# A change to a kernel

A Trainium2 kernel in raw Bass. Each change is traced through the code before it is run; then its result is given, and at the end why.

## The inputs

From the reference program:

~~~python
D_MODEL = 1024
BATCH = 1
SEQ = 512
DEPTH = 1
N_MIXERS = 2
RMS_EPS = 1e-6
DN_HEAD_DIM = 128
DN_HEADS = D_MODEL // DN_HEAD_DIM
DN_WIDTH = DN_HEADS * DN_HEAD_DIM
DN_CONV = 4
DN_CHUNK = 64
DN_IN = 4 * DN_WIDTH + 2 * DN_HEADS
SWA_HEAD_DIM = 64
SWA_HEADS = D_MODEL // SWA_HEAD_DIM
SWA_KV_HEADS = SWA_HEADS // 8
SWA_GROUP = SWA_HEADS // SWA_KV_HEADS
SWA_QKV = (SWA_HEADS + 2 * SWA_KV_HEADS) * SWA_HEAD_DIM
WINDOW = 128
SWA_BLOCK = WINDOW
NUM_BUCKETS = 32
MAX_DISTANCE = 128
D_FF = 4 * D_MODEL
N_DN_LAYERS = (DEPTH + N_MIXERS - 1) // N_MIXERS
N_SWA_LAYERS = DEPTH // N_MIXERS
NSA_HEADS = 8
NSA_KV_GROUPS = 2
NSA_HPG = NSA_HEADS // NSA_KV_GROUPS
NSA_HEAD_DIM = 64
NSA_WIDTH = NSA_HEADS * NSA_HEAD_DIM
NSA_KV_WIDTH = NSA_KV_GROUPS * NSA_HEAD_DIM
CMP_BLOCK = 32
CMP_STRIDE = 16
CMP_HIDDEN = 128
SLC_BLOCK = 64
SLC_TOPK = 16
WINDOW_2 = 512
N_BRANCH = 3
FORCED_SCORE = 1.0e4
MLA_HEADS = 8
MLA_NOPE_DIM = 64
MLA_ROPE_DIM = 32
MLA_V_DIM = 64
Q_BLOCK = 128
def setup_inputs(seed=0):
    out = dict(first_inputs(seed))
    for name, value in second_inputs(seed + 1).items():
        if name != "x":
            out[name + "_2"] = value
    return out
def setup_inputs(seed=0):
    import zlib
    import numpy as np
    out = dict(_drawn_inputs(seed))
    spreads = {}
    factors = {'norm_mix': 2.87,
     'norm_mlp': 3.322,
     'norm_final': 3.005,
     'dn_norm_w': 4.762,
     'ada_b_2': 8.0,
     'norm_g_2': 8.0,
     'cmp_pos_2': 8.0,
     'cmp_k_w1_2': 7.184,
     'cmp_k_w2_2': 6.742,
     'q_norm_g_2': 8.0,
     'w_q_up_2': 3.256,
     'kv_norm_g_2': 8.0,
     'final_norm_g_2': 2.818}
    for name, (base, spread) in spreads.items():
        noise = np.random.default_rng([zlib.crc32(name.encode()), seed]).standard_normal(out[name].shape)
        drawn = base * np.exp(spread * noise) if base else spread * noise
        out[name] = __import__('jax').numpy.asarray(drawn.astype(out[name].dtype))
    for name, factor in factors.items():
        out[name] = (out[name] * factor).astype(out[name].dtype)
    return out
~~~

## The kernel

This version passes the check below. Parts that the changes do not touch are left out, as marked.

~~~python
from contextlib import ExitStack
import numpy as np
import concourse.bass as bass
from concourse import mybir
P = 128
D = 1024
T = 512
KT = D // P
CH = T // P
H = 8
FF = 4 * D
QUARTERS = FF // D
EPS = 1e-6
F_INV, F_Q, F_R, F_W, F_C0, F_C = 7, 4, 4, 11, 6, 4
RING = 4
NEG = -1e30
BA_LEAD = 96
# ... lines 18 to 20 left out
U_TWO = U_MLP + 2 * KT * QUARTERS
QH, DK = 8, 64
MN, MR = 64, 32
MD = MN + MR
CMP_BLOCK, CMP_STRIDE, CMP_HID = 32, 16, 128
# ... lines 26 to 35 left out
TWO = ["kc", "vc", "gate", "vs", "vw", "q0", "q1", "q2", "q3", "ks", "kw", "cq0", "cq1", "ckv", "kr"]
# ... lines 37 to 43 left out
LEVELS = [1, 2, 4, 8, 16, 32, 64]
NL = len(LEVELS)
def side_by_side(parts):
    cols, at, blocks = {}, 0, []
    for name, block in parts.items():
        cols[name] = (at, at + block.shape[1])
# ... lines 50 to 52 left out
def shape_constants():
# ... lines 54 to 63 left out
    parts["eps"] = np.tile(np.array([[EPS, 4 * EPS]]), (P, 1))
    return side_by_side(parts)
def shape_constants_2():
# ... lines 67 to 80 left out
    for name, first, width in (("freq", 0, 64), ("freq_m", 64, 32)):
        half = width // 2
        inv = np.float32(10000.0) ** (-np.arange(half, dtype=np.float32) / np.float32(half))
# ... lines 84 to 90 stand in the diff
    VEC_AT[_name] = NVEC
    NVEC += _rows
def build(nc, A, out, const_cols, const2_cols):
# ... lines 94 to 96 left out
    with ctx:
# ... lines 98 to 100 left out
        def sb(name, shape, dt=F32):
            o = place[0]
            place[0] += ((int(np.prod(shape[1:])) * 4 + 31) // 32) * 32
            return at(name, shape, dt, o)
        def sem(name):
            return ctx.enter_context(nc.semaphore(name))
        xT = sb("xT", [P, KT, T])
        hhi = sb("hhi", [P, KT, T], F32R)
        hlo = sb("hlo", [P, KT, T], F32R)
        stage = sb("stage", [P, RING, KT, P])
        whi = sb("whi", [P, RING, KT, P], F32R)
# ... lines 112 to 114 left out
        const = sb("const", [P, nconst])
        K = {n: const[:, a:b] for n, (a, b) in const_cols.items()}
# ... lines 117 to 119 left out
        V = {n: vec[:, VEC_AT[n]:VEC_AT[n] + r] for n, r in VEC_ROWS.items()}
# ... lines 121 to 131 left out
        qT = [sb(f"qT{b}", [P, T]) for b in range(2)]
        kT = [sb(f"kT{b}", [P, T]) for b in range(2)]
        vT = sb("vT", [P, T])
        zs = sb("zs", [P, T])
        acc = sb("acc", [P, T])
# ... lines 137 to 142 left out
        cols = [sb(f"cols{b}", [P, 12, CH]) for b in range(2)]
# ... lines 144 to 235 left out
        y = sb("y", [P, CH, D])
        assert place[0] <= small
# ... lines 238 to 247 stand in the diff
        dtb = sb("dtb", [P, 2, H])
        assert place[0] <= scratch
# ... lines 250 to 256 stand in the diff
            mod_c mod_in mod_done c2_in pos_in cpos_in w2_in wv_in act_steps dve_steps pool_steps pe_steps
            e_sq e_add z_th z_done xa_done q_staged at_s at_max at_neg at_exp at_t at_tev at_o at_inv
            at_coef at_done p_ps p_ev p_rot p_cos p_sin p_q w_ps w_ev mlp_relu mlp_f mlp_hi mlp_lo v_ps v_ev
# ... lines 260 to 265 stand in the diff
        STEPS = {
            "pe": ["modulation", "square sums", "positions turned"]
                  + ["aux gate", "aux vs", "aux vw", "aux q0", "hidden k", "aux q1", "aux q2", "hidden v", "aux q3",
                     "aux ks", "second layer", "aux kw", "rotate kc", "block scores", "sum cq", "aux kr", "sum ckv",
# ... lines 270 to 308 left out
        def known(x, v):
            return isinstance(x, int) and x == v
        w_in_T = A["dn_w_in"][0].rearrange("(k p) c -> p k c", p=P)
# ... lines 312 to 314 left out
        FN = 4 * D
        BA_N = BA_LEAD + 16
# ... lines 317 to 339 left out
            return 2 + i % 3
        block = ctx.enter_context(nc.Block())
# ... lines 342 to 350 stand in the diff
                    src = src.rearrange("a c -> (a c)")
                sp.dma_start(rows[VEC_AT[name]:VEC_AT[name] + r, 0, :],
                             src.rearrange("(r p) -> r p", p=P)).then_inc(s["vec_in"], 16)
            for tap in range(4):
                sp.dma_start(rows[tap * 24:(tap + 1) * 24, 1, :],
# ... lines 356 to 368 stand in the diff
                    load(h * 4 + 4 + j, j, w_in_T[:, :, bass.ds((h + ahead) * P + sec * D, P)])
            load(DN_UNITS - 1, (DN_UNITS - 1) % RING, w_in_T[:, :, 3 * D + 7 * P:4 * D])
            for m in range(KT):
                load(U_OUT + m, (U_OUT + m) % RING, w_out_T[:, :, m * P:(m + 1) * P])
            sp.wait_ge(s["w_used"], U_OUT + 1)
            ada_T = A["ada_w_2"][0].rearrange("(k p) c -> p k c", p=P)
            def mod_rows(kk):
                sp.wait_ge(s["mod_done"], kk * 3 + 3)
# ... lines 377 to 389 left out
            for a, name in enumerate(TWO):
                n = U_TWO + a
                if name[0] == "q":
                    m = int(name[1])
                    sp.wait_ge(s["w_lo"], n - RING + 1)
                    for half in range(2):
                        c = m * DK + half * 4 * DK
                        sp.dma_start(stage[:, n % RING, :, half * DK:(half + 1) * DK], w_in2_T[:, :, c:c + DK])\
                            .then_inc(w_in[n % RING], 16)
# ... lines 399 to 401 left out
                if a == RING - 1:
                    sp.wait_ge(s["w_used"], U_TWO)
                    sp.dma_start(const2[:, :], A["consts2"]).then_inc(s["c2_in"], 16)
                    sp.dma_start(pos_i[:, :], A["positions_2"].broadcast_to([P, T])).then_inc(s["pos_in"], 16)
                    for half in range(2):
                        sp.dma_start(cpos[0:CMP_BLOCK, half * DK:(half + 1) * DK], A["cmp_pos_2"][0]).then_inc(s["cpos_in"], 16)
                    for n, name in enumerate(("k", "k", "v")):
                        sp.dma_start(w2c[:, n], A[f"cmp_{name}_w2_2"][0]).then_inc(s["w2_in"], 16)
                if a == 6:
                    after(sp, "dve", f"x normed {KT - 1}")
                    for w, name1 in enumerate(("k", "v")):
                        for half in range(2):
                            sp.dma_start(w1[w][half * DK:(half + 1) * DK],
                                         A[f"cmp_{name1}_w1_2"][0].rearrange("(l d) h -> d l h", d=DK)).then_inc(w1_in[w], 16)
# ... lines 416 to 421 left out
            sp.dma_start(wv[:, :, :], kv_up[:, :, MN:]).then_inc(s["wv_in"], 16)
            def latent_weights(h, par, wait=True):
                if wait:
                    sp.wait_ge(s["p_ps"], h - 1)
                sp.dma_start(wq[:, par], q_up[bass.ds(h, 1)].rearrange("h p k c -> p (h k) c")).then_inc(wq_in[par], 16)
                sp.dma_start(wk[:, par], k_up[bass.ds(h, 1), :, 0:MN].rearrange("h r c -> r (h c)")).then_inc(wq_in[par], 16)
# ... lines 428 to 441 left out
            for half in range(2):
                after(sp, "act", f"out rows {half * 4 + 3}")
                for c in range(CH):
                    sp.dma_start(out[c * P:(c + 1) * P, half * 512:(half + 1) * 512],
                                 y[:, c, half * 512:(half + 1) * 512]).then_inc(s["out_done"], 16)
            sp.wait_ge(s["out_done"], 16 * 2 * CH)
        @block.scalar
        def _(act):
            def split_hi(n, slot, cols=P, halves=0, ks=KT):
                if isinstance(n, int) and n >= U_TWO + TWO.index("q0"):
                    halves = 16
                act.wait_ge(w_in[slot], (n - slot) * (16 // RING) + 16 + halves)
# ... lines 454 to 488 stand in the diff
                act.activation(th[:, :], acc[:, :], ACT.Tanh, scale=0.5).then_inc(s["tanh"], 1)
            def squares(h, w, src):
                act.wait_ge(s["seq_ready"], h * 3 + w + 1)
# ... lines 492 to 506 stand in the diff
            act.activation(gtmp[:, 0], batok[:, :, 0:H], ACT.Tanh, scale=0.5).then_inc(s["gate_act"], 1)
            act.wait_ge(s["gate_dve"], 2)
# ... lines 509 to 521 stand in the diff
                    act.wait_ge(s["attn_ready"], h) if w else act.wait_ge(s["low_ready"], h * 4)
                act.activation((dec, decT)[w][:, :, :], ps[:, 4 + w, :].rearrange("p (c i) -> p c i", c=CH), ACT.Exp)\
                    .then_inc(s["dexp"], 1)
            def norm_roots(h, col):
                act.wait_ge(s["norm_dve"], h * 5 + 2)
                act.activation(col[:, 2:4, :], col[:, 0:2, :], ACT.Sqrt).then_inc(s["norm_act"], 1)
# ... lines 528 to 531 left out
            def out_hi(h):
                act.wait_ge(s["g_f"], h + 1)
                act.activation(ahi[0][:, bass.ds(h, 1), :], gf[:, :].unsqueeze(1), ACT.Copy).then_inc(s["g_hi"], 1)
            def level(h, li):
# ... lines 536 to 538 left out
                lv = LEVELS[li]
# ... lines 540 to 542 left out
            def head(h, par, last):
# ... lines 544 to 565 left out
                for c in range(CH):
                    act.wait_ge(s["v_ps"], h * 4 + c + 1)
                    act.activation(vnew[:, c, :], ps[:, 3, 0:P], ACT.Copy).then_inc(s["v_ev"], 1)
                    if c:
# ... lines 570 to 572 left out
                        act.activation(o1[:, :], ps[:, 3, P:2 * P], ACT.Copy,
                                       scale=gates[:, bass.ds(h, 1), 1, c]).then_inc(s["o1_ev"], 1)
# ... lines 575 to 588 left out
                act.wait_ge(s["w_used"], zn + 1)
                act.activation(th[:, :], ps[:, 0, :], ACT.Tanh, scale=0.5).then_inc(s["ztanh"], 1)
                if last:
                    split_hi(DN_UNITS + 3, (DN_UNITS + 3) % RING)
# ... lines 593 to 599 stand in the diff
                head(j * 2 + 2, 0, False)
            head(H - 1, 1, True)
            out_root(H - 1, cols[1])
# ... lines 603 to 620 stand in the diff
                def hidden_hi(m):
                    act.wait_ge(s["mlp_f"], q * KT + m + 1)
                    act.activation(ahi[par][:, m], af[:, m % 2], ACT.Copy).then_inc(s["mlp_hi"], 1)
                for m in range(KT):
                    act.wait_ge(s["w_used"], n0 + m + 1)
# ... lines 626 to 649 left out
            for a, name in enumerate(TWO):
                act.wait_ge(s["w_used"], U_TWO + a + 1)
                src = ps[:, (U_TWO + a) % 2, :]
                if name in ("kc", "vc"):
                    dst = (kcT, vcT)[a][:, :]
                elif name[0] == "c":
                    dst = cn[:, a - TWO.index("cq0")]
                else:
# ... lines 658 to 660 left out
                    dst = raw[:, x % 3]
# ... lines 662 to 689 left out
            def soft(i, n, exp_scale, keys, bank):
# ... lines 691 to 694 left out
                act.activation(prob[:, i % 2, 0:keys], ps[:, bank, 0:keys], ACT.Exp, scale=exp_scale,
                               bias=aneg[:, i % 2:i % 2 + 1], accum_out=asum[:, i % 2:i % 2 + 1]).then_inc(s["at_exp"], 1)
# ... lines 697 to 708 left out
            with act.Fori(0, 2) as j:
# ... lines 710 to 713 left out
                def between(i):
                    if i % 8 == 1 and i > 1:
# ... lines 716 to 719 left out
                        act.activation(zth[:, :], ps[:, u % 2, :], ACT.Tanh, scale=0.5).then_inc(s["z_th"], 1)
# ... lines 721 to 729 left out
            with act.Fori(0, 2) as j:
                def projected(hh):
# ... lines 732 to 735 left out
                    act.activation(km[0:MN, hh % 2], ps[0:MN, turn_bank("k", hh), :], ACT.Copy).then_inc(s["p_ev"], 1)
# ... lines 737 to 754 left out
            done(act.activation(ors[:, :], ps[:, 2, :], ACT.Sqrt, bias=K["eps"][:, 0:1]), "out root")
            for k in range(KT):
                after(act, "pe", f"back {k}")
                done(act.activation(y[:, :, k * P:(k + 1) * P], ps[:, 4 + k % 2, :].rearrange("p (c i) -> p c i", c=CH),
                                    ACT.Copy), f"out rows {k}")
# ... lines 760 to 781 stand in the diff
                else:
                    pool.wait_ge(s["dps"], h * 2 + w)
                pool.tensor_tensor(gd[:, :, :], bc_mid(K[("after", "upto")[w]], CH), bc(gcol[:, :], P), ALU.mult)\
# ... lines 785 to 800 left out
            def head(h, par, last):
# ... lines 802 to 805 left out
                if not last:
# ... lines 807 to 810 left out
                    split_lo(h * 4 + 9, 1)
                    split_lo(h * 4 + 10, 2)
                else:
                    split_lo(DN_UNITS + 3, (DN_UNITS + 3) % RING)
# ... lines 815 to 820 stand in the diff
                head(j * 2 + 2, 0, False)
            head(H - 1, 1, True)
# ... lines 823 to 829 stand in the diff
                for m in range(KT):
                    split_lo(n0 + RING + m, (U_MLP + m) % RING)
                    pool.wait_ge(s["mlp_hi"], q * KT + m + 1)
                    pool.tensor_tensor(alo[par][:, m], af[:, m % 2], ahi[par][:, m], ALU.subtract)\
# ... lines 834 to 864 left out
            with pool.Fori(0, 2) as j:
                for hh in range(4):
# ... lines 867 to 871 left out
                    if hh:
                        split_lo(j * 4 + U_OUT2 + RING + hh - 1, hh - 1, ks=KH)
                split_lo(j * 4 + U_OUT2 + RING + 3, 3, ks=KH)
            for k in range(KH, KT):
                mix_low(k)
            for m in range(KT - RING):
# ... lines 878 to 914 stand in the diff
                .then_inc(s["ba_col"], 1)
# ... lines 916 to 926 left out
            dve.scalar_tensor_tensor(out=glog[:, :, :], in0=gtmp[:, 3], scalar=-1.0, in1=bc_mid(dtb[:, 1, :], CH),
# ... lines 928 to 934 stand in the diff
                dve.wait_ge(s["ss_ps"], h + 1)
                dve.tensor_scalar(col[:, 0:2, :], ps[:, 4, 0:8].rearrange("p (w c) -> p w c", w=2), 4 * EPS, None,
                                  ALU.add).then_inc(s["norm_dve"], 1)
                dve.wait_ge(s["norm_dve"], h * 5 + 1)
                dve.reciprocal(col[:, 0:2, :], col[:, 0:2, :]).then_inc(s["norm_dve"], 1)
# ... lines 940 to 952 left out
            def level(h, li, invT):
                lv = LEVELS[li]
# ... lines 955 to 958 left out
                dve.tensor_tensor(odd, odd, r[:, 0], ALU.subtract).then_inc(s["inv_ready"], 1)
                if li < NL - 1:
                    dve.tensor_tensor(even, even, r[:, 1], ALU.subtract).then_inc(s["inv_ready"], 1)
# ... lines 962 to 970 left out
            def out_scale(h, col):
                dve.wait_ge(s["o_act"], h + 1)
                dve.reciprocal(col[:, 10, :], col[:, 9, :]).then_inc(s["o_stat"], 1)
# ... lines 974 to 994 left out
            def head(h, par, last):
# ... lines 996 to 998 left out
                dve.tensor_tensor(inv[:, :, :], bc_mid(K["ident"], CH), lev[:, 0], ALU.subtract)\
                    .then_inc(s["inv_ready"], 1)
                dve.wait_ge(s["inv_ps"], h + 1)
                dve.tensor_tensor(invT[:, :, :], bc_mid(K["ident"], CH),
                                  ps[:, 4, :].rearrange("p (c i) -> p c i", c=CH), ALU.subtract)\
# ... lines 1004 to 1069 left out
                if not last:
                    norms(h + 1, cols[1 - par])
                    lower(h + 1, cols[1 - par])
                dve.wait_ge(s["ztanh"], h + 1)
                if not first:
                    dve.wait_ge(s["g_f"], h)
                dve.scalar_tensor_tensor(out=zs[:, :], in0=th[:, :], scalar=1.0, in1=ps[:, 0, :],
# ... lines 1077 to 1082 stand in the diff
            with dve.Fori(0, H // 2 - 1) as j:
                head(j * 2 + 1, 1, False)
                head(j * 2 + 2, 0, False)
            head(H - 1, 1, True)
            out_stats(H - 1, cols[1])
# ... lines 1088 to 1090 left out
            for m in range(KT):
                dve.wait_ge(s["w_used"], U_OUT + m + 1)
                dve.tensor_tensor(xT[:, m], xT[:, m], ps[:, (U_OUT + m) % 2, :], ALU.add).then_inc(s["res"], 1)
                if m == 0:
                    dve.wait_ge(s["mod_c"], 1)
                    dve.scalar_tensor_tensor(out=cact[:, :], in0=cact[:, :], scalar=1.0, in1=V["c_2"],
# ... lines 1097 to 1108 stand in the diff
                if j == 0:
                    dve.wait_ge(s["mod_c"], 2)
                    dve.wait_ge(s["mod_in"], kk * 16 + 16)
                dve.wait_ge(s["mod_done"], kk * 3 + j + 1)
                cut = slice(j * D, (j + 1) * D)
                dve.scalar_tensor_tensor(out=mod_acc[:, cut], in0=mod_w[:, cut], scalar=cact[:, bass.ds(kk, 1)],
                                         in1=mod_acc[:, cut], op0=ALU.mult, op1=ALU.add).then_inc(s["mod_done"], 1)
            def quarter(q, par):
# ... lines 1117 to 1124 left out
                for m in range(KT):
                    dve.wait_ge(s["w_used"], n0 + KT + m + 1)
                    dve.tensor_tensor(xT[:, m], xT[:, m], ps[:, (U_MLP + m) % 2, :], ALU.add).then_inc(s["res"], 1)
# ... lines 1128 to 1145 left out
            done(dve.scalar_tensor_tensor(out=mod[:, 3 * KT:4 * KT], in0=mod[:, KT:2 * KT], scalar=1.0, in1=V["norm_g_2"],
                                          op0=ALU.add, op1=ALU.mult), "mod gain 1")
            after(dve, "dve", "mod gain 1")
            done(dve.tensor_tensor(mod[:, 3 * KT:4 * KT], mod[:, 3 * KT:4 * KT], V["norm_final"], ALU.mult), "mod gain 2")
# ... lines 1150 to 1172 left out
                done(dve.scalar_tensor_tensor(out=xT[:, k], in0=xT[:, k], scalar=V["norm_final"][:, k:k + 1],
                                              in1=rr1[:, :], op0=ALU.mult, op1=ALU.mult), f"x normed {k}")
            dve.wait_ge(s["c2_in"], 16)
            dve.tensor_copy(identb[:, :], K["ident"])
# ... lines 1177 to 1201 left out
            def window(w, src):
# ... lines 1203 to 1205 left out
                for g in range(2):
                    for half in range(2):
                        r, cut = slice(g * DK, (g + 1) * DK), slice(half * CMP_STRIDE, (half + 1) * CMP_STRIDE)
# ... lines 1209 to 1364 left out
            with dve.Fori(0, 2) as j:
# ... lines 1366 to 1374 left out
                def between_m(i):
                    if i % 4 == 2 and i < 12:
                        rotate(i // 4 + 1)
                    if i % 4 == 1 and i < 16:
                        u = i // 4
                        dve.wait_ge(s["w_used"], j * 4 + U_OUT2 + u + 1)
# ... lines 1381 to 1391 left out
            for m in range(KT):
                dve.wait_ge(s["w_used"], U_OUT2 + KT + m + 1)
# ... lines 1394 to 1401 left out
                done(dve.scalar_tensor_tensor(out=onorm[:, k % 2], in0=xT[:, k], scalar=V["final_norm_g_2"][:, k:k + 1],
                                              in1=orr[:, :], op0=ALU.mult, op1=ALU.mult), f"y {k}")
        @block.tensor
        def _(pe):
            def unit_parts(n, slot, hi, lo, width=P, ready=None, ks=range(KT)):
                pe.wait_ge(s["w_lo"], n + 1)
                bank = ps[0:width, slot % 2, :]
                todo = [(k, w, x) for k in ks for w, x in ((whi, hi), (whi, lo), (wlo, hi))]
                for i, (k, w, x) in enumerate(todo):
                    if ready is not None and i % 3 == 0:
                        ready(k)
                    mm = pe.matmul(bank, w[:, slot, k - ks[0], 0:width], x[:, k], start=(i == 0), stop=(i == len(todo) - 1))
                    if i == len(todo) - 1:
                        mm.then_inc(s["w_used"], 1)
                    yield
# ... lines 1417 to 1450 stand in the diff
                mm = pe.matmul(ps[:, 4, 32 * n:32 * n + 32], K[m], g2, start=True, stop=True)
            mm.then_inc(s["gate_ps"], 1)
            def chunk(t, c):
                return t[:, c * P:(c + 1) * P]
            def decay_sums(h, w):
                pe.wait_ge(s["dz_in"], h * 2 + w + 1)
                if w == 0:
                    pe.wait_ge(s["gate_ready"], 4) if known(h, 0) else pe.wait_ge(s["inv_ready"], h * 13)
# ... lines 1459 to 1488 left out
            def head(h, par, last):
# ... lines 1490 to 1502 left out
                stream = fillers()
# ... lines 1504 to 1514 left out
                for li in range(1, NL):
                    lv = LEVELS[li]
                    pe.wait_ge(s["lev_ready"], h * 7 + li + 1)
                    pe.wait_ge(s["inv_ready"], h * 13 + 2 * li)
                    def half(t, odd):
# ... lines 1520 to 1582 left out
                    if c < 3:
                        fill(F_C)
# ... lines 1585 to 1592 stand in the diff
                head(j * 2 + 1, 1, False)
# ... lines 1594 to 1601 stand in the diff
            for m in range(KT):
                if m >= 2:
                    pe.wait_ge(s["res"], m - 1)
# ... lines 1605 to 1618 stand in the diff
                    unit(n0 + KT + m, (U_MLP + m) % RING, ahi[par], alo[par],
                         ready=(lambda k: pe.wait_ge(s["mlp_lo"], q * KT + k + 1)) if m == 0 else None)
# ... lines 1621 to 1631 left out
            def aux(name):
# ... lines 1633 to 1638 left out
                bank, src = ps[:, 2 + x % 2, :], raw[:, x % 3]
# ... lines 1640 to 1788 left out
            with pe.Fori(0, 2) as j:
                def out_units():
                    for u in range(4):
                        if u >= 2:
                            pe.wait_ge(s["xa_done"], j * 4 + u - 1)
                        yield from unit_parts(j * 4 + U_OUT2 + u, u, hhi, hlo, ks=range(KH),
                                              ready=(lambda k: after(pe, "pool", f"mix low {k}")) if u == 0 else None)
# ... lines 1796 to 1826 left out
                stream = out_units()
# ... lines 1828 to 1844 left out
            for m in range(KT):
                if m >= 2:
                    after(pe, "dve", f"x {m - 2}")
                unit(U_OUT2 + KT + m, m % RING, hhi, hlo, ks=range(KH, KT),
                     ready=(lambda k: after(pe, "pool", f"mix low {k}")) if m == 0 else None)
# ... lines 1850 to 1866 left out
def kernel(**inputs):
# ... lines 1868 to 1870 left out
    arrays, A = {}, {}
    def give(name, a):
        arrays[name] = a
        A[name] = nc.dram_tensor(name, a.shape, mybir.dt.from_np(a.dtype), kind="ExternalInput").ap()
    for name in _INS:
        give(name, np.ascontiguousarray(inputs[name]))
    consts, cols = shape_constants()
# ... lines 1878 to 1884 left out
~~~

## The check

Each version is built for the chip and then run in the instruction-level simulator with its race detector on. The run must end, and the outputs must be finite and agree with the reference within bounds. A version can fail by a data race, a semaphore race, a deadlock, NaN or inf, wrong values, a read of memory that it has not written, or a refusal by the build. The simulator fills memory that was never written with NaN and refuses most reads of bytes that still belong to an earlier tile.

## Change 1, to the kernel above

~~~diff
--- before.py
+++ after.py
@@ -84,7 +84,7 @@
         f = np.array([inv[(p - first) % width % half] if first <= p < (P if first == 0 else 96) else 0.0 for p in range(P)])
         parts[name] = f[:, None]
     return side_by_side(parts)
-VEC_ROWS = {"norm_mix": KT, "norm_mlp": KT, "norm_final": KT, "norm_g_2": KT, "final_norm_g_2": KT,
+VEC_ROWS = {"norm_mlp": KT, "norm_final": KT, "norm_g_2": KT, "final_norm_g_2": KT,
             "ada_b_2": 3 * KT, "q_norm_g_2": 2, "kv_norm_g_2": 1, "dn_norm_w": 1, "c_2": KT}
 VEC_AT, NVEC = {}, 0
 for _name, _rows in VEC_ROWS.items():
@@ -238,10 +238,11 @@
         place[0] = act_at
         xn = sb("xn", [P, CH, D])
         rows = sb("rows", [P, 2, P])
-        sqn = sb("sqn", [P, 2, T])
-        rs = sb("rs", [P, T])
-        rr = sb("rr", [P, T])
-        hf = sb("hf", [P, 2, T])
+        gbc = sb("gbc", [P, D])
+        xr = sb("xr", [P, 2, D])
+        epsc, rootc = sb("epsc", [P, 1]), sb("rootc", [P, 1])
+        msq = sb("msq", [P, CH])
+        rtok = sb("rtok", [P, 2, CH])
         ba = sb("ba", [P, T])
         batok = sb("batok", [P, CH, 16])
         gtmp = sb("gtmp", [P, 4, CH, H])
@@ -250,7 +251,7 @@
         ps = ctx.enter_context(nc.psum_tensor("ps", [P, 8, T], F32))
         U = [ps[:, 0, :], ps[:, 1, :]]
         s = {}
-        for name in """const_in x_in vec_in vec_tr vec_col xtr xev out_done w_hi w_lo w_used n_sq n_stat n_sqrt n_rstd
+        for name in """ident_in const_in gbc_in ba_hi eps_set x_sq x_rms x_inv x_nrm h_tr h_hi h_lo xev_d xev_a vec_in vec_tr vec_col xtr out_done w_hi w_lo w_used n_sq n_stat n_sqrt n_rstd
             n_h n_hi n_lo ba_ev ba_tr ba_col gate_in gate_act gate_dve gate_ps gate_ready half_ready conv0
             conv1 tanh seq_ready ztanh z_ready dz_in g_col dps dexp dmask sqs ss_ps norm_dve norm_act kk_ps
             kn_ps low_ready attn_ready kside lev_ready inv_ps inv_ready q_zero q_ps q_ev r_ps vn_ps vb_ready
@@ -260,6 +261,7 @@
             st_ps st_ready o_ps o1_ps o1_ev o_ready o_stat o_act o_scaled o_tr g_f g_hi g_lo res""".split():
             s[name] = sem(name)
         w_in = [sem(f"w_in{r}") for r in range(RING)]
+        x_in = [sem(f"x_in{c}") for c in range(CH)]
         w1_in = [sem(f"w1_in{b}") for b in range(2)]
         wq_in = [sem(f"wq_in{b}") for b in range(2)]
         tiles = range(KT)
@@ -342,9 +344,13 @@
         @block.sync
         def _(sp):
             for c in range(CH):
-                sp.dma_start(xn[:, c, :], A["x"][0, c * P:(c + 1) * P, :]).then_inc(s["x_in"], 16)
-                if c == 0:
-                    sp.dma_start(const[:, :], A["consts"]).then_inc(s["const_in"], 16)
+                sp.dma_start(xn[:, c, :], A["x"][0, c * P:(c + 1) * P, :]).then_inc(x_in[c], 16)
+            def load(n, slot, src, cols=P, ks=KT):
+                if not isinstance(n, int) or n >= RING:
+                    sp.wait_ge(s["w_lo"], n - RING + 1)
+                sp.dma_start(stage[:, slot, 0:ks, 0:cols], src).then_inc(w_in[slot], 16)
+            load(0, 0, w_in_T[:, :, FN - BA_LEAD:FN + 16], BA_N)
+            load(1, 1, w_in_T[:, :, 0:P])
             for name, r in VEC_ROWS.items():
                 src = A[name]
                 if len(src.shape) == 2:
@@ -356,13 +362,8 @@
                              A["dn_conv_w"][0, tap].rearrange("(r p) -> r p", p=P)).then_inc(s["vec_in"], 16)
             sp.dma_start(dtb[:, 0, :], A["dn_dt_bias"].broadcast_to([P, H])).then_inc(s["gate_in"], 16)
             sp.dma_start(dtb[:, 1, :], A["dn_a_log"].broadcast_to([P, H])).then_inc(s["gate_in"], 16)
-            def load(n, slot, src, cols=P, ks=KT):
-                if not isinstance(n, int) or n >= RING:
-                    sp.wait_ge(s["w_lo"], n - RING + 1)
-                sp.dma_start(stage[:, slot, 0:ks, 0:cols], src).then_inc(w_in[slot], 16)
-            load(0, 0, w_in_T[:, :, 0:P])
-            load(1, 1, w_in_T[:, :, D:D + P])
-            load(2, 2, w_in_T[:, :, FN - BA_LEAD:FN + 16], BA_N)
+            sp.dma_start(const[:, P:], A["consts"][:, P:]).then_inc(s["const_in"], 16)
+            load(2, 2, w_in_T[:, :, D:D + P])
             load(3, 3, w_in_T[:, :, 2 * D:2 * D + P])
             with sp.Fori(0, H - 1) as h:
                 for j, (sec, ahead) in enumerate(((Q, 1), (KK_, 1), (ZZ, 0), (VV, 1))):
@@ -454,35 +455,30 @@
                 if not isinstance(n, int) or n >= RING:
                     act.wait_ge(s["w_used"], n - RING + 1)
                 act.activation(whi[:, slot, 0:ks, 0:cols], stage[:, slot, 0:ks, 0:cols], ACT.Copy).then_inc(s["w_hi"], 1)
-            def norm_squares(m, k):
-                if m * KT + k >= 2:
-                    act.wait_ge(s["n_stat"], m * KT + k - 1)
-                act.activation(sqn[:, k % 2], xT[:, k], ACT.Square).then_inc(s["n_sq"], 1)
-            def norm_rest(m):
-                act.wait_ge(s["n_stat"], (m + 1) * KT)
-                act.activation(rs[:, :], ps[:, 2, :], ACT.Sqrt, bias=K["eps"][:, 0:1]).then_inc(s["n_sqrt"], 1)
-            def norm_hi(m):
-                for k in range(KT):
-                    act.wait_ge(s["n_h"], m * KT + k + 1)
-                    act.activation(hhi[:, k], hf[:, k % 2], ACT.Copy).then_inc(s["n_hi"], 1)
-            act.wait_ge(s["const_in"], 16)
-            for k in range(KT):
-                act.wait_ge(s["xtr"], k + 1)
-                act.activation(xT[:, k], ps[:, 3 + k % 4, :], ACT.Copy).then_inc(s["xev"], 1)
-                act.wait_ge(s["xev"], k + 1)
-                norm_squares(0, k)
-            norm_rest(0)
-            split_hi(0, 0)
-            split_hi(1, 1)
-            split_hi(2, 2, BA_N)
-            norm_hi(0)
-            split_hi(3, 3)
+            act.dma_start(const[:, 0:P], A["consts"][:, 0:P]).then_inc(s["ident_in"], 16)
+            act.dma_start(gbc[:, :], A["norm_mix"].broadcast_to([P, D])).then_inc(s["gbc_in"], 16)
+            act.wait_ge(s["eps_set"], 1)
+            act.activation(rootc[:, :], epsc[:, :], ACT.Sqrt)
+            for c in range(CH):
+                act.wait_ge(x_in[c], 16)
+                act.activation(ps[:, 6:8, :], xn[:, c, :].rearrange("p (b n) -> p b n", b=2), ACT.Square,
+                               scale=float(D) ** -0.5, accum_out=msq[:, c:c + 1]).then_inc(s["x_sq"], 1)
+                act.wait_ge(s["x_sq"], c + 1)
+                act.activation(rtok[:, 0, c:c + 1], msq[:, c:c + 1], ACT.Sqrt, bias=epsc[:, :]).then_inc(s["x_rms"], 1)
+            for f in range(2 * CH):
+                c, half = f // 2, f % 2
+                act.wait_ge(s["h_tr"], f + 1)
+                act.activation(hhi[:, half * 4:half * 4 + 4, c * P:(c + 1) * P],
+                               ps[:, 2 + f % 4, :].rearrange("p (k i) -> p k i", k=4), ACT.Copy).then_inc(s["h_hi"], 1)
+            for n in range(1, 4):
+                split_hi(n, n)
             def tap0(h, seq):
                 u = h * 3 + seq
-                act.wait_ge(s["w_used"], h * 4 + (0, 1, 3)[seq] + 1)
+                early = known(h, 0) and seq < 2
+                act.wait_ge(s["w_used"], h * 4 + (0, 1, 3)[seq] + (2 if early else 1))
                 if not known(u, 0):
                     act.wait_ge(s["seq_ready"], u)
-                act.activation(acc[:, :], ps[:, (0, 1, 1)[seq], :], ACT.Copy,
+                act.activation(acc[:, :], ps[:, (1 - seq) if early else (0, 1, 1)[seq], :], ACT.Copy,
                                scale=convw[:, 9 + seq, bass.ds(h, 1)]).then_inc(s["conv0"], 1)
             def seq_tanh(h, seq):
                 act.wait_ge(s["conv1"], (h * 3 + seq) * 3 + 3)
@@ -492,15 +488,6 @@
                 if not known(h, 0):
                     act.wait_ge(s["ss_ps"], h)
                 act.activation(sq[:, w], src[:, :], ACT.Square).then_inc(s["sqs"], 1)
-            act.wait_ge(s["vec_col"], 2)
-            tap0(0, 0)
-            seq_tanh(0, 0)
-            squares(0, 0, qT[0])
-            split_hi(4, 0)
-            tap0(0, 1)
-            seq_tanh(0, 1)
-            squares(0, 1, kT[0])
-            split_hi(5, 1)
             act.wait_ge(s["gate_in"], 32)
             act.activation(dtb[:, 1, :], dtb[:, 1, :], ACT.Exp).then_inc(s["gate_act"], 1)
             act.wait_ge(s["ba_col"], 1)
@@ -509,13 +496,15 @@
             act.activation(gtmp[:, 2], gtmp[:, 2], ACT.Exp, scale=-1.0).then_inc(s["gate_act"], 1)
             act.wait_ge(s["gate_act"], 3)
             act.activation(gtmp[:, 2], gtmp[:, 2], ACT.Ln, bias=1.0).then_inc(s["gate_act"], 1)
+            act.wait_ge(s["vec_col"], 2)
+            tap0(0, 0)
             act.wait_ge(s["gate_ps"], 1)
             for n in range(3):
                 act.activation(gates[:, :, 1 + n, :].rearrange("p h c -> p c h"),
                                ps[:, 4, 32 * n:32 * n + 32].rearrange("p (c h) -> p c h", h=H),
                                ACT.Exp).then_inc(s["gate_ready"], 1)
             act.activation(cact[:, :], V["c_2"], ACT.Tanh, scale=0.5).then_inc(s["mod_c"], 1)
-            split_hi(6, 2)
+            seq_tanh(0, 0)
             def decays(h, w):
                 act.wait_ge(s["dps"], h * 2 + w + 1)
                 if not known(h, 0):
@@ -593,7 +582,17 @@
                 else:
                     split_hi(h * 4 + 10, 2)
             decays(0, 0)
+            squares(0, 0, qT[0])
             decays(0, 1)
+            split_hi(4, 0)
+            tap0(0, 1)
+            for k in range(4, KT):
+                act.wait_ge(s["xtr"], k + 1)
+                act.activation(xT[:, k], ps[:, (2, 3, 6, 7)[k - 4], :], ACT.Copy).then_inc(s["xev_a"], 1)
+            seq_tanh(0, 1)
+            squares(0, 1, kT[0])
+            split_hi(5, 1)
+            split_hi(6, 2)
             head(0, 0, False)
             with act.Fori(0, H // 2 - 1) as j:
                 head(j * 2 + 1, 1, False)
@@ -603,18 +602,18 @@
             out_hi(H - 1)
             def next_hi(n, slot):
                 split_hi(n + RING, slot)
-            def squares1(m, k):
+            def squares1(k):
                 act.wait_ge(s["res"], k + 1)
                 if k >= 2:
-                    act.wait_ge(s["n_stat"], m * KT + k - 1)
+                    act.wait_ge(s["n_stat"], k - 1)
                 act.activation(nsq[:, k % 2], xT[:, k], ACT.Square).then_inc(s["n_sq"], 1)
             for m in range(KT):
                 next_hi(U_OUT + m, (U_OUT + m) % RING)
-                squares1(1, m)
-            act.wait_ge(s["n_stat"], 2 * KT)
+                squares1(m)
+            act.wait_ge(s["n_stat"], KT)
             act.activation(rs1[:, :], ps[:, 2, :], ACT.Sqrt, bias=K["eps"][:, 0:1]).then_inc(s["n_sqrt"], 1)
             for k in range(KT):
-                act.wait_ge(s["n_h"], KT + k + 1)
+                act.wait_ge(s["n_h"], k + 1)
                 act.activation(hhi[:, k], hf1[:, k % 2], ACT.Copy).then_inc(s["n_hi"], 1)
             def quarter(q, par):
                 n0 = U_MLP + q * 16
@@ -760,22 +759,16 @@
         @block.gpsimd
         def _(pool):
             def split_lo(n, slot, cols=P, ks=KT):
-                pool.wait_ge(s["w_hi"], n + 1)
+                pool.wait_ge(s["ba_hi"], 1) if known(n, 0) else pool.wait_ge(s["w_hi"], n)
                 pool.tensor_tensor(wlo[:, slot, 0:ks, 0:cols], stage[:, slot, 0:ks, 0:cols], whi[:, slot, 0:ks, 0:cols],
                                    ALU.subtract).then_inc(s["w_lo"], 1)
-            split_lo(0, 0)
-            for k in range(KT):
-                pool.wait_ge(s["n_hi"], k + 1)
-                pool.tensor_tensor(hlo[:, k], hf[:, k % 2], hhi[:, k], ALU.subtract).then_inc(s["n_lo"], 1)
-            split_lo(1, 1)
-            split_lo(2, 2, BA_N)
+            pool.memset(epsc[:, :], EPS).then_inc(s["eps_set"], 1)
             for lv in LEVELS[1:]:
-                if lv == 2:
-                    pool.wait_ge(s["n_stat"], KT)
                 pool.memset(qlev[lv][:, :, :], 0.0).then_inc(s["q_zero"], 1)
-            split_lo(3, 3)
-            for n in range(4, 7):
-                split_lo(n, n % RING)
+            pool.wait_ge(w_in[0], 16)
+            pool.tensor_copy(whi[:, 0, :, 0:BA_N], stage[:, 0, :, 0:BA_N]).then_inc(s["ba_hi"], 1)
+            for n in range(4):
+                split_lo(n, n, BA_N if n == 0 else P)
             def decay_sums(h, w):
                 if w == 0:
                     pool.wait_ge(s["g_col"], h + 1)
@@ -815,6 +808,8 @@
             decay_sums(0, 0)
             decay_sums(0, 1)
             decay_mask(0)
+            for n in range(4, 7):
+                split_lo(n, n % RING)
             head(0, 0, False)
             with pool.Fori(0, H // 2 - 1) as j:
                 head(j * 2 + 1, 1, False)
@@ -823,7 +818,7 @@
             for m in range(KT):
                 split_lo(U_OUT + RING + m, (U_OUT + m) % RING)
             for k in range(KT):
-                pool.wait_ge(s["n_hi"], KT + k + 1)
+                pool.wait_ge(s["n_hi"], k + 1)
                 pool.tensor_tensor(hlo[:, k], hf1[:, k % 2], hhi[:, k], ALU.subtract).then_inc(s["n_lo"], 1)
             def quarter(q, par):
                 n0 = U_MLP + q * 16
@@ -878,37 +873,50 @@
                 split_lo(U_OUT2 + KT + m + RING, m % RING, ks=KH)
         @block.vector
         def _(dve):
+            def x_normed(c):
+                if c >= 2:
+                    dve.wait_ge(s["h_tr"], (c - 1) * 2)
+                dve.wait_ge(s["x_rms"], c + 1)
+                dve.reciprocal(rtok[:, 1, c:c + 1], rtok[:, 0, c:c + 1]).then_inc(s["x_inv"], 1)
+                dve.wait_ge(s["x_inv"], c + 1)
+                dve.scalar_tensor_tensor(out=xr[:, c % 2], in0=xn[:, c, :], scalar=rtok[:, 1, c:c + 1], in1=gbc[:, :],
+                                         op0=ALU.mult, op1=ALU.mult).then_inc(s["x_nrm"], 1)
+            def h_low(f):
+                c, half = f // 2, f % 2
+                cut = (slice(0, P), slice(half * 4, half * 4 + 4), slice(c * P, (c + 1) * P))
+                dve.wait_ge(s["h_hi"], f + 1)
+                dve.tensor_tensor(hlo[cut], ps[:, 2 + f % 4, :].rearrange("p (k i) -> p k i", k=4), hhi[cut], ALU.subtract)\
+                    .then_inc(s["h_lo"], 1)
+            dve.wait_ge(s["gbc_in"], 16)
+            x_normed(0)
+            x_normed(1)
+            for c in range(CH):
+                for half in range(2):
+                    h_low(c * 2 + half)
+                if c < 2:
+                    x_normed(c + 2)
             dve.wait_ge(s["vec_tr"], 1)
             dve.tensor_copy(vec[:, :], ps[:, 7, 0:NVEC]).then_inc(s["vec_col"], 1)
             dve.tensor_copy(convw[:, :, :], ps[:, 7, P:P + 96].rearrange("p (a h) -> p a h", h=H))\
                 .then_inc(s["vec_col"], 1)
             dve.wait_ge(s["vec_col"], 2)
             dve.tensor_scalar(V["dn_norm_w"], V["dn_norm_w"], 0.5, None, ALU.mult).then_inc(s["half_ready"], 1)
-            def norm(m, gain):
-                dve.wait_ge(s["n_sqrt"], m + 1)
-                dve.reciprocal(rr[:, :], rs[:, :]).then_inc(s["n_rstd"], 1)
-                dve.wait_ge(s["n_rstd"], m + 1)
-                for k in range(KT):
-                    if m * KT + k >= 2:
-                        dve.wait_ge(s["n_lo"], m * KT + k - 1)
-                    dve.scalar_tensor_tensor(out=hf[:, k % 2], in0=xT[:, k], scalar=gain[:, k:k + 1], in1=rr[:, :],
-                                             op0=ALU.mult, op1=ALU.mult).then_inc(s["n_h"], 1)
-            norm(0, V["norm_mix"])
             def tap(h, seq, t):
                 u = h * 3 + seq
                 dve.wait_ge(s["conv0"], u + 1) if t == 1 else dve.wait_ge(s["conv1"], u * 3 + t - 1)
-                dve.scalar_tensor_tensor(out=acc[:, t:T], in0=ps[:, (0, 1, 1)[seq], 0:T - t],
+                early = known(h, 0) and seq < 2
+                dve.scalar_tensor_tensor(out=acc[:, t:T], in0=ps[:, (1 - seq) if early else (0, 1, 1)[seq], 0:T - t],
                                          scalar=convw[:, (3 - t) * 3 + seq, bass.ds(h, 1)], in1=acc[:, t:T],
                                          op0=ALU.mult, op1=ALU.add).then_inc(s["conv1"], 1)
             def silu2(h, seq, dst):
                 dve.wait_ge(s["tanh"], h * 3 + seq + 1)
                 dve.scalar_tensor_tensor(out=dst[:, :], in0=th[:, :], scalar=1.0, in1=acc[:, :],
                                          op0=ALU.add, op1=ALU.mult).then_inc(s["seq_ready"], 1)
-            for seq, dst in ((0, qT[0]), (1, kT[0])):
+            def conv(seq, dst):
                 for t in range(1, 4):
                     tap(0, seq, t)
                 silu2(0, seq, dst)
-            dve.wait_ge(s["w_used"], 3)
+            dve.wait_ge(s["w_used"], 1)
             dve.tensor_copy(ba[BA_LEAD:BA_N, :], ps[BA_LEAD:BA_N, 0, :]).then_inc(s["ba_ev"], 1)
             dve.wait_ge(s["ba_tr"], 1)
             dve.tensor_copy(batok[:, :, :], ps[:, 5, 0:CH * 16].rearrange("p (c n) -> p c n", c=CH))\
@@ -928,7 +936,6 @@
                                      op0=ALU.mult, op1=ALU.mult).then_inc(s["gate_dve"], 1)
             dve.tensor_scalar(gates[:, :, 0, :].rearrange("p h c -> p c h"), gtmp[:, 0], 0.5, 0.5,
                               ALU.mult, ALU.add).then_inc(s["gate_ready"], 1)
-            dve.wait_ge(s["gate_ready"], 4)
             def gate(h, n):
                 return gates[:, bass.ds(h, 1), n, :].rearrange("p a c -> p (a c)")
             def norms(h, col):
@@ -1077,6 +1084,12 @@
                                          op0=ALU.add, op1=ALU.mult).then_inc(s["z_ready"], 1)
             dve.wait_ge(s["gate_dve"], 4)
             decay_col(0)
+            conv(0, qT[0])
+            for k in range(4):
+                dve.wait_ge(s["xtr"], k + 1)
+                dve.tensor_copy(xT[:, k], ps[:, (2, 3, 6, 7)[k], :]).then_inc(s["xev_d"], 1)
+            conv(1, kT[0])
+            dve.wait_ge(s["gate_ready"], 4)
             norms(0, cols[0])
             lower(0, cols[0])
             head(0, 0, False)
@@ -1097,12 +1110,12 @@
                                              op0=ALU.add, op1=ALU.mult).then_inc(s["mod_c"], 1)
                     for j in range(3):
                         dve.memset(mod_acc[:, j * D:(j + 1) * D], 0.0).then_inc(s["mod_done"], 1)
-            dve.wait_ge(s["n_sqrt"], 2)
+            dve.wait_ge(s["n_sqrt"], 1)
             dve.reciprocal(rr1[:, :], rs1[:, :]).then_inc(s["n_rstd"], 1)
-            dve.wait_ge(s["n_rstd"], 2)
+            dve.wait_ge(s["n_rstd"], 1)
             for k in range(KT):
                 if k >= 2:
-                    dve.wait_ge(s["n_lo"], KT + k - 1)
+                    dve.wait_ge(s["n_lo"], k - 1)
                 dve.scalar_tensor_tensor(out=hf1[:, k % 2], in0=xT[:, k], scalar=V["norm_mlp"][:, k:k + 1],
                                          in1=rr1[:, :], op0=ALU.mult, op1=ALU.mult).then_inc(s["n_h"], 1)
             def modulate(kk, j):
@@ -1417,34 +1430,43 @@
             def unit(*a, **kw):
                 for _ in unit_parts(*a, **kw):
                     pass
-            pe.wait_ge(s["const_in"], 16)
             ident = K["ident"]
-            pe.wait_ge(s["x_in"], 16 * CH)
-            for k in range(KT):
+            pe.wait_ge(s["ident_in"], 16)
+            for f in range(2 * CH):
+                c, half = f // 2, f % 2
+                pe.wait_ge(s["x_nrm"], c + 1)
+                if f >= 4:
+                    pe.wait_ge(s["h_lo"], f - 3)
+                for k in range(4):
+                    mm = pe.transpose(ps[:, 2 + f % 4, k * P:(k + 1) * P],
+                                      xr[:, c % 2, (half * 4 + k) * P:(half * 4 + k + 1) * P], ident)
+                mm.then_inc(s["h_tr"], 1)
+            def raw_turn(k):
                 if k >= 4:
-                    pe.wait_ge(s["xev"], k - 3)
+                    pe.wait_ge(s["xev_d"], k - 3)
                 for c in range(CH):
-                    mm = pe.transpose(ps[:, 3 + k % 4, c * P:(c + 1) * P], xn[:, c, k * P:(k + 1) * P], ident)
+                    mm = pe.transpose(ps[:, (2, 3, 6, 7)[k % 4], c * P:(c + 1) * P], xn[:, c, k * P:(k + 1) * P], ident)
                 mm.then_inc(s["xtr"], 1)
-                def stat(k):
-                    pe.wait_ge(s["n_sq"], k + 1)
-                    pe.matmul(ps[:, 2, :], K["mean"], sqn[:, k % 2], start=(k == 0), stop=(k == KT - 1))\
-                        .then_inc(s["n_stat"], 1)
-                if k >= 1:
-                    stat(k - 1)
-            stat(KT - 1)
+            def some(stream, n):
+                for _ in range(n):
+                    next(stream, None)
+            unit(0, 0, hhi, hlo, BA_N, ready=lambda k: pe.wait_ge(s["h_lo"], 7 + k // 4))
             pe.wait_ge(s["vec_in"], 16 * (len(VEC_ROWS) + 4))
+            pe.wait_ge(s["x_sq"], CH)
             pe.transpose(ps[:, 7, 0:NVEC], rows[0:NVEC, 0, :], ident[0:NVEC, 0:NVEC])
             pe.transpose(ps[:, 7, P:P + 96], rows[0:96, 1, :], ident[0:96, 0:96]).then_inc(s["vec_tr"], 1)
-            unit(0, 0, hhi, hlo, ready=lambda k: pe.wait_ge(s["n_lo"], k + 1))
-            unit(1, 1, hhi, hlo)
-            pe.wait_ge(s["conv1"], 3)
-            unit(2, 2, hhi, hlo, BA_N)
+            stream = unit_parts(1, 1, hhi, hlo)
+            some(stream, 6)
             pe.wait_ge(s["ba_ev"], 1)
             for c in range(CH):
                 mm = pe.transpose(ps[:, 5, c * 16:(c + 1) * 16], ba[BA_LEAD:BA_N, c * P:(c + 1) * P],
                                   ident[BA_LEAD:BA_N, BA_LEAD:BA_N])
             mm.then_inc(s["ba_tr"], 1)
+            some(stream, 24)
+            pe.wait_ge(s["vec_col"], 2)
+            for k in range(4):
+                raw_turn(k)
+            pe.wait_ge(s["const_in"], 16)
             pe.wait_ge(s["gate_dve"], 4)
             g2 = glog[:, :, :].rearrange("p c h -> p (c h)")
             for n, m in enumerate(("upto", "after", "ones")):
@@ -1585,8 +1607,15 @@
                 if not last:
                     pair_products(h + 1, qT[1 - par], kT[1 - par])
                 fill(96)
+            stream = unit_parts(2, 2, hhi, hlo)
+            some(stream, 12)
             decay_sums(0, 0)
+            some(stream, 8)
             decay_sums(0, 1)
+            some(stream, 24)
+            for k in range(4, KT):
+                raw_turn(k)
+            pe.wait_ge(s["xev_a"], 4)
             pair_products(0, qT[0], kT[0])
             head(0, 0, False)
             with pe.Fori(0, H // 2 - 1) as j:
@@ -1594,8 +1623,8 @@
                 head(j * 2 + 2, 0, False)
             head(H - 1, 1, True)
             out_turn(H - 1)
-            def stat1(m, k):
-                pe.wait_ge(s["n_sq"], m * KT + k + 1)
+            def stat1(k):
+                pe.wait_ge(s["n_sq"], k + 1)
                 pe.matmul(ps[:, 2, :], K["mean"], nsq[:, k % 2], start=(k == 0), stop=(k == KT - 1))\
                     .then_inc(s["n_stat"], 1)
             pe.wait_ge(s["z_ready"], H)
@@ -1605,14 +1634,14 @@
                 unit(U_OUT + m, (U_OUT + m) % RING, ahi[0], alo[0],
                      ready=(lambda k: pe.wait_ge(s["g_lo"], k + 1)) if m == 0 else None)
                 if m:
-                    stat1(1, m - 1)
-            stat1(1, KT - 1)
+                    stat1(m - 1)
+            stat1(KT - 1)
             def quarter(q, par):
                 n0 = U_MLP + q * 16
                 for m in range(KT):
                     pe.wait_ge(s["mlp_relu"], q * KT + m - 1) if m >= 2 else pe.wait_ge(s["res"], q * KT + KT - 1 + m)
                     unit(n0 + m, (U_MLP + m) % RING, hhi, hlo,
-                         ready=(lambda k: pe.wait_ge(s["n_lo"], KT + k + 1)) if m == 0 else None)
+                         ready=(lambda k: pe.wait_ge(s["n_lo"], k + 1)) if m == 0 else None)
                 for m in range(KT):
                     pe.wait_ge(s["mlp_relu"], q * KT + KT - 1 + m) if m < 2 else \
                         pe.wait_ge(s["res"], KT + q * KT + m - 1)
~~~

### Trace

1. Hunks in order.
 - `VEC_ROWS` drops `norm_mix`; `NVEC` falls by 8.
 - `sqn`, `rs`, `rr`, `hf` go; `gbc`, `xr`, `epsc`, `rootc`, `msq`, `rtok` come.
 - Semaphores: new names, and `x_in` becomes a list per chunk.
 - Sync: loads of units 0 and 1 move forward; unit 0 is now the beta/alpha columns, 1 is Q, 2 is K; only `const[:, P:]` is loaded here.
 - Scalar: DMAs for `const[:, 0:P]` and `gbc`, row statistics, `hhi` from banks 2 to 5, new order of taps, `xT` for k = 4 to 7.
 - GpSimd: unit 0's `whi` copy, `split_lo` on `w_hi >= n`, `qlev` memsets moved first without `n_stat`.
 - Vector: `x_normed`, `h_low`, conv split in two, `gate_ready` wait moved down, `xT` for k = 0 to 3.
 - Tensor: transposes of `xr`, `raw_turn`, `const_in` moved later, units woven with other work.
 - Second norm: counts of `n_*` shifted down.

2. Space. Removed: 4096 + 2048 + 2048 + 4096 = 12288 bytes. Added: 4096 + 8192 + 4 × 32 = 12416. Growth is 128 bytes against `scratch`, whose value is on left-out lines; the total cannot be formed.

3. Row statistics. Square writes `ps[:, 6:8, :]` with scale 1024^-0.5 = 1/32, so `msq` is the mean square, and Sqrt with `bias=epsc` follows after `x_sq >= c + 1`. `epsc` is written by the GpSimd memset and waited for through `eps_set`. ScalarE may write fp32 to PSUM. The next Square also comes after that `x_sq` wait, so the rewrites of banks 6 and 7 are ordered.

4. `xr` slots. `x_normed(2)` rewrites slot 0 after `h_tr >= 2`, which is both halves of chunk 0; `x_normed(3)` waits for 4. Transpose f = 4 rewrites bank 2 after `h_lo >= 1`, f = 7 rewrites bank 5 after `h_lo >= 4`. `h_low(f)` itself follows `h_hi`, so both readers of the bank have finished. Vector reaches `x_normed(2)` after `h_low(1)`, which needs only chunk 0: no cycle.

5. Weight counts. Unit 0 has `ba_hi`; Scalar's first `split_hi` is unit 1, making `w_hi` 1. `split_lo(1)` waits 1, `split_lo(3)` waits 3, `split_lo(6)` waits 6. Does GpSimd read `stage` slot 0 before its load? `pool.wait_ge(w_in[0], 16)` closes it. The reload of slot 0 waits `w_lo >= 1`, after both GpSimd reads. `split_hi(4, 0)` waits `w_used >= 1`, so unit 0 has finished with `whi` slot 0.

6. Unit banks. Unit 0 goes to bank 0, Q to 1, K to 0. `tap0(0, 0)` waits `w_used` 2 and reads bank 1; `tap0(0, 1)` waits 3 and reads bank 0. Unit 2 overwrites bank 0 after PE's `ba_ev` wait. The indices agree. Later units run in `fillers`, which is left out.

7. Raw turns. Bank 7 holds vector rows until `vec_col >= 2`, which PE waits for; bank 6 is covered by `x_sq >= CH`. `raw_turn(4)` reuses bank 2 after `xev_d >= 1`, `raw_turn(7)` bank 7 after `xev_d >= 4`. Scalar reads k = 4 from bank 2 after `xtr >= 5`. Before `pair_products`, PE waits `xev_a >= 4`. Vector's first copies come after `conv(0, qT[0])`, whose `silu2` follows Scalar's `gate_ps` wait and so the first four raw turns; those turns wait for none of the copies, so nothing circles.

8. Constants: who orders each reader after its DMA? The load is now split. `ident_in` guards PE's use of the identity; that it occupies columns 0 to 127 rests on left-out lines of `shape_constants`. The remainder, `const[:, P:]`, raises `const_in`, and the only printed wait for it is PE's, after four raw turns and before the gate matmuls. `upto` and `after` cannot also lie in the 128 columns that the identity fills, so they come with the second DMA.

9. Which other engines read that remainder early? GpSimd does: `pool.tensor_tensor(gd[:, :, :], bc_mid(K[("after", "upto")[w]], CH), ...)`. For w = 0 its wait is `g_col >= h + 1`; only w = 1 waits `dps`. So `decay_sums(0, 0)` reads `K["after"]` on the strength of `g_col >= 1` alone.

10. Does `g_col` 1 imply `const_in`? Vector raises it from `decay_col(0)`, now straight after `dve.wait_ge(s["gate_dve"], 4)`. The diff removes the `gate_ready >= 4` wait that stood ahead and puts it after `conv(1, kT[0])`. Formerly `gate_ready` and the whole start followed PE's first instruction, a `const_in` wait. Now Vector's ancestors are `vec_tr`, `ba_tr`, and Scalar's gate activations through `gate_act`. PE issues `vec_tr` and `ba_tr` before it reaches `pe.wait_ge(s["const_in"], 16)`. Scalar's Exp, Tanh, Exp and Ln wait `gate_in`, `ba_col`, `gate_dve` and `gate_act`, and come before `gate_ps`. None follows `const_in`. The body of `decay_col` and part of the gate code are left out; the printed lines give no such wait.

11. Could another DMA stand in? GpSimd has already met `w_hi` 3, and so Scalar's `w_in[2]` and `w_in[3]`, loads issued after the constants from Sync. The Trainium skill's page "DMA: Bandwidth & Descriptors" says completion is not FIFO per issuing engine and that only the full semaphore count tells that a DMA's data has landed. A later load's arrival likely does not order the constants' write before this read.

12. What would the bytes be? Constants are issued early and the chain to `g_col` is long, so the values have probably arrived. That leaves a missing order between a DMA write and a GpSimd read, which a race detector judges by semaphores rather than by luck. Step 9's w = 1 read is safe: `dps` 1 comes from PE after `const_in`. Scalar's later `K["eps"]` follows `gate_ps`, also safe.

13. The `qlev` memsets. The `n_stat >= KT` wait is gone and they now run before `x` lands. Whether `qlev` shares bytes with `xn` or `rows` depends on left-out allocations; the matter stays open.

14. Second norm. `n_stat` restarts: `squares1(2)` waits 1, the root waits 8, `n_h` and `n_lo` count from 1. All four engines were shifted by `KT` together.

15. Weighing. Counts, banks and liveness hold in the printed lines. The first fault is the unordered read of `const[:, P:]` by GpSimd in `decay_sums(0, 0)`, present on every schedule because no semaphore links it to the DMA. The `qlev` memsets are a possible second race. The forecast is a data race report, with doubt left for a wait hidden in `decay_col`.

Verdict before the run: it fails with a data race (chance of passing: 22 in 100).

### Result

The version passed the check. It also gave the right result on a Trainium2 chip.

## Why change 1 passed

A near version failed with a semaphore race:

~~~text
SemaphoreRace: Activation (I-605) increments semaphore 118:w_hi from 1 to 2 and is not ordered after Pool (I-2446)'s wait for it >= 1, which can be met by Pool (I-2444) (incremented it to 1) and also by this update: on hardware the wait may pass after either.
~~~

From that version to this one:

~~~diff
--- before.py
+++ after.py
@@ -252,5 +252,5 @@
         U = [ps[:, 0, :], ps[:, 1, :]]
         s = {}
-        for name in """ident_in const_in gbc_in eps_set x_sq x_rms x_inv x_nrm h_tr h_hi h_lo xev_d xev_a vec_in vec_tr vec_col xtr out_done w_hi w_lo w_used n_sq n_stat n_sqrt n_rstd
+        for name in """ident_in const_in gbc_in ba_hi eps_set x_sq x_rms x_inv x_nrm h_tr h_hi h_lo xev_d xev_a vec_in vec_tr vec_col xtr out_done w_hi w_lo w_used n_sq n_stat n_sqrt n_rstd
             n_h n_hi n_lo ba_ev ba_tr ba_col gate_in gate_act gate_dve gate_ps gate_ready half_ready conv0
             conv1 tanh seq_ready ztanh z_ready dz_in g_col dps dexp dmask sqs ss_ps norm_dve norm_act kk_ps
@@ -760,5 +760,5 @@
         def _(pool):
             def split_lo(n, slot, cols=P, ks=KT):
-                pool.wait_ge(s["w_hi"], n + 1)
+                pool.wait_ge(s["ba_hi"], 1) if known(n, 0) else pool.wait_ge(s["w_hi"], n)
                 pool.tensor_tensor(wlo[:, slot, 0:ks, 0:cols], stage[:, slot, 0:ks, 0:cols], whi[:, slot, 0:ks, 0:cols],
                                    ALU.subtract).then_inc(s["w_lo"], 1)
@@ -767,5 +767,5 @@
                 pool.memset(qlev[lv][:, :, :], 0.0).then_inc(s["q_zero"], 1)
             pool.wait_ge(w_in[0], 16)
-            pool.tensor_copy(whi[:, 0, :, 0:BA_N], stage[:, 0, :, 0:BA_N]).then_inc(s["w_hi"], 1)
+            pool.tensor_copy(whi[:, 0, :, 0:BA_N], stage[:, 0, :, 0:BA_N]).then_inc(s["ba_hi"], 1)
             for n in range(4):
                 split_lo(n, n, BA_N if n == 0 else P)
~~~

The place most easily broken is the weight handshake, because GpSimd now makes unit 0's `whi` and Scalar makes units 1 onward. In the near version both engines raised `w_hi`. Pool's `split_lo(0)` waited for 1, which its own `tensor_copy` was to supply; Scalar's splits wait on loads, not on that copy, so either engine could supply the 1. The message names this: Activation (I-605) against the wait of Pool (I-2446), meant for Pool (I-2444). Had Scalar's increment come first, the subtraction could have begun before the copy of `whi[:, 0, :, 0:BA_N]` was complete.

The passing version gives the copy its own semaphore: `.then_inc(s["ba_hi"], 1)`, with `pool.wait_ge(s["ba_hi"], 1) if known(n, 0) else pool.wait_ge(s["w_hi"], n)`. `w_hi` then has one incrementing engine in the printed code, and unit n is its nth increment, so n replaces n + 1. The deciding rule is that an increment which a wait does not count, but which could meet it too, must be ordered after that wait or after the increments it counts; in the near version Scalar's was ordered after neither.

The run also reported no race on the split constants. The printed lines hold this for GpSimd's `K["after"]` read: Sync issues `const[:, P:]` before `load(2, ...)`, Scalar waits for that load, and GpSimd waits for Scalar's `w_hi`. That does order the constants' write before the read, because each SDMA engine's increment for the later load lands after that engine's earlier writes, and both transfers run on all 16 engines.

The trace in hindsight. Steps 11, 12 and 15 went wrong; the waits listed in steps 9 and 10 are as printed. Step 10 noted that the body of `decay_col` is unseen, yet step 15 called the race "present on every schedule because no semaphore links it to the DMA". Step 11 does not hold: the later load's arrival does order the constants' write before the read. Step 12 repeated the fault by calling the order missing. The order of issue on the Sync queue, together with the wait for the later load's full count, explains the silence. The one correct chip run does not prove an order.

Step 5 counted `w_hi` correctly but did not ask who else could raise it. The two `then_inc` lines, `ba_hi` in GpSimd and `w_hi` in `split_hi`, showed before the run that the obvious shared-semaphore race was closed. The recounts in steps 2, 4, 7 and 14 hold. Step 4's remark that `h_low(1)` needs only chunk 0 is false, since Scalar's `h_hi` loop follows the statistics of all four chunks; those need nothing from Vector, so there is still no cycle. Step 13's second race was left as a possibility; the run reported none.

To carry over. When one unit's producer moves to another engine, list every increment that can meet each wait on the shared semaphore and renumber the remaining waits. When an ordering chain passes through unseen code, do not rank a missing order as certain.
